# A change to a kernel

A Trainium2 kernel in raw Bass. Each change is traced through the code before it is run; then its result is given, and at the end why.

## The inputs

From the reference program:

~~~python
D_MODEL = 1024
BATCH = 1
SEQ = 128
DEPTH = 2
DEC_BATCH = 1
DEC_SEQ = 256
PAST_LEN = 128
GRID_W = 64
N_HEADS_NA = 8
HEAD_DIM_NA = 64
WIN_H = 8
WIN_W = 16
N_HEADS_MLA = 8
QK_NOPE_DIM = 64
QK_ROPE_DIM = 32
V_HEAD_DIM = 64
Q_LORA_RANK = 256
KV_LORA_RANK = 128
D_NA = N_HEADS_NA * HEAD_DIM_NA
D_MLA = N_HEADS_MLA * V_HEAD_DIM
D_MIX = D_NA + D_MLA
PROJ_SPLITS = (D_NA, 2 * D_NA, 3 * D_NA, 3 * D_NA + Q_LORA_RANK, 3 * D_NA + Q_LORA_RANK + KV_LORA_RANK)
D_IN_PROJ = 3 * D_NA + Q_LORA_RANK + KV_LORA_RANK + QK_ROPE_DIM
N_EXPERTS = 16
N_EXPERT_GROUPS = 4
EXPERTS_PER_GROUP = N_EXPERTS // N_EXPERT_GROUPS
GROUP_SCORE_K = 2
TOP_K = 2
D_EXPERT = 512
ROPE_THETA = 10000.0
RMS_EPS = 1e-6
Q_BLOCK = 128
NA_SCALE = HEAD_DIM_NA ** -0.5
MLA_SCALE = (QK_NOPE_DIM + QK_ROPE_DIM) ** -0.5
kernel_name = 'natten_mla_grouped_moe_prefix_dit'
~~~

The reference program's inputs, by name, type and shape:

~~~text
x_prompt: float32 [1, 128, 1024]
x_sample: float32 [1, 256, 1024]
cache_nat_k: float32 [1, 2, 128, 8, 64]
cache_nat_v: float32 [1, 2, 128, 8, 64]
cache_mla_ckv: float32 [1, 2, 128, 128]
cache_mla_krope: float32 [1, 2, 128, 32]
c: float32 [1, 1024]
c_ctx: float32 [1024]
norm1_g: float32 [2, 1024]
norm2_g: float32 [2, 1024]
w_ada: float32 [2, 1024, 6144]
b_ada: float32 [2, 6144]
w_in: float32 [2, 1024, 1952]
q_norm_g: float32 [2, 256]
w_uq: float32 [2, 256, 768]
kv_norm_g: float32 [2, 128]
w_ukv: float32 [2, 128, 1024]
rpb: float32 [2, 8, 15, 31]
w_out: float32 [2, 1024, 1024]
w_router: float32 [1024, 16]
b_router: float32 [16]
w_gate: float32 [2, 16, 1024, 512]
w_up: float32 [2, 16, 1024, 512]
w_down: float32 [2, 16, 512, 1024]
final_norm_g: float32 [1024]
~~~

## The kernel

This version passes the check below. Parts that the changes do not touch are left out, as marked.

~~~python
import numpy as np
import concourse.bass as bass
from concourse import mybir
from contextlib import ExitStack
P = 128
D = 1024
KD = D // P
CTX, LAT = 128, 256
TOK = CTX + LAT
NT = TOK // P
DEPTH = 2
HEADS, HD = 8, 64
# ... lines 13 to 25 left out
UNITS_E = E_ALL + sum(SPARE)
# ... lines 27 to 29 left out
EPS = 1e-6
NA_SCALE = HD ** -0.5
MLA_SCALE = QKD ** -0.5
SEGS = ((0, CTX, 0), (CTX, TOK, 1))
# ... lines 34 to 37 left out
OUT_DMAS = 4
COND_COLS = 32
MOD_AT = 128
# ... lines 41 to 46 stand in the diff
    def __init__(self, eng, sem):
        self.eng, self.sem, self.n = eng, sem, 0
    def did(self, ins):
        ins.then_inc(self.sem, 1)
        self.n += 1
    def sync(self):
        self.eng.wait_ge(self.sem, self.n)
class Loads:
    def __init__(self):
        self.table, self.holder, self.landed = {}, {}, [0] * NSMALL
    def add(self, key, places, release):
# ... lines 58 to 64 left out
def plan_loads():
    t = Loads()
    for l in range(DEPTH):
# ... lines 68 to 70 left out
        for n, key in enumerate(names):
            b = 2 * (n % 4)
            t.add(key, (b, b + 1), first + n)
        first += len(names)
        u = 0
        for n in (E_ALL,) + SPARE:
            for i in range(n):
# ... lines 78 to 80 left out
                for half in range(2):
                    t.add(("g", l, u, half), (at + 2 * half,), up + half)
                    t.add(("u", l, u, half), (at + 2 * half + 1,), up + half)
                for half in range(2):
                    t.add(("d", l, u, half), (at + 4 + half,), down + half)
# ... lines 86 to 88 left out
def build(nc, a, outs, scratch, h_rows, y_rows):
    f32, i32 = mybir.dt.float32, mybir.dt.int32
    ALU, ACT, AX = mybir.AluOpType, mybir.ActivationFunctionType, mybir.AxisListType
    with ExitStack() as ctx:
# ... lines 93 to 103 left out
        xT = tiles(take(KD * TOK), KD)
        hT_flat = take(KD * TOK)
        hT = tiles(hT_flat, KD)
        wide = take(KD * TOK)
        xn = tiles(wide, KD)
        tokx = tiles(wide, NT)
# ... lines 110 to 112 left out
        qkT = tiles(extra[:, 0:8 * TOK], 8)
        probs_flat = extra[:, 8 * TOK:16 * TOK]
        vtok = tiles(extra[:, 16 * TOK:16 * TOK + NT * D_NA], NT)
        kcT = tiles(extra[:, 16 * TOK + NT * D_NA:16 * TOK + NT * D_NA + 4 * P], 4)
        kc_tok = take(D_NA)
        vc = take(D_NA)
        prob = probs_flat[:, 0:4 * TOK].rearrange("p (u i n) -> p u i n", u=2, i=2)
        probT = probs_flat[:, 4 * TOK:8 * TOK].rearrange("p (u i n) -> p u i n", u=2, i=2)
        rest = tiles(probs_flat[:, 0:NT * REST], NT)
        cqn = tiles(probs_flat[:, 1248:1248 + NT * RANK_Q], NT)
        cqT = tiles(probs_flat[:, 2016:2016 + 2 * TOK], 2)
# ... lines 124 to 127 left out
        latent_flat = take(HEADS * TOK + HEADS * 4 * P + 4 * D_NA)
        qmT = tiles(latent_flat[:, 0:HEADS * TOK], HEADS)
# ... lines 130 to 132 left out
        bias = tiles(bias_flat, HEADS)
# ... lines 134 to 148 left out
        consts = take(C_N)
        ident = consts[:, C_ID:C_ID + P]
        tri = consts[:, C_TRI:C_TRI + P]
        ones = consts[:, C_ONE:C_ONE + P]
        mask = consts[:, C_MASK:C_MASK + GRID]
        cos = tiles(consts[:, C_COS:C_COS + 64], 2)
        sin = tiles(consts[:, C_SIN:C_SIN + 64], 2)
        slot_base = consts[:, C_SLOT:C_SLOT + E_ALL]
# ... lines 157 to 163 stand in the diff
        place_no = consts[:, C_PLACE:C_PLACE + 2 * NT]
        fold = consts[:, C_FOLD:C_FOLD + 8].rearrange("p (g s) -> p g s", g=4)
        sum_groups = consts[:, C_SUM:C_SUM + E_ALL]
        w_r = tiles(take(KD * COND_COLS), KD)
        b_r = take(E_ALL)
        rows = k_out[:, 0:3 * P]
        vec = tiles(take(3 * 66), 3)
        cond = take(16).rearrange("p (k s) -> p k s", k=8)
        cond_e = take(16)
        cond_wide = tiles(take(KD * COND_COLS), KD)
        ada_rows = take(512)
        kvg = tiles(take(2 * P), 2)
        rstd = take(QUART)
        mod = take(96).rearrange("p (c k s) -> p c k s", c=6, k=KD)
        gain = take(32).rearrange("p (n k s) -> p n k s", n=2, k=KD)
        eps = take(1)
        stat = take(6)
        rstat = vec[:, 2, 58:64]
        neg_max = take(4)
        sums = take(8)
# ... lines 184 to 190 stand in the diff
        cmp = work[:, 0:4 * 48]
        group_hot = tiles(take(12), NT)
        cum = [take(E_ALL + 8) for _ in range(2)]
        spare_t = work
        pick = vec[:, 2, 24:24 + 6 * NT]
        w_tok = vec[:, 2, 42:42 + 2 * NT]
        ctl_f = vec[:, 2, 48:50 + sum(SPARE)]
        ctl = ctx.enter_context(nc.sbuf_tensor("ctl", [P, 2 + sum(SPARE)], i32))
        row_i = ctx.enter_context(nc.sbuf_tensor("row_i", [P, 2 * UNITS_E], i32))
        psum = ctx.enter_context(nc.psum_tensor("psum", [P, 8, 512], f32))
        bank = [psum[:, b, :] for b in range(8)]
        def sem(name):
            return ctx.enter_context(nc.semaphore(name))
        consts_in, rows_in, x_in, router_in, pad_in = (sem(n) for n in ("consts_in", "rows_in", "x_in", "router_in", "pad_in"))
        cache_in = sem("cache_in")
        pad_zero, rpb_stored, bias_in, bias_ready, kr_zero = (sem(n) for n in (
            "pad_zero", "rpb_stored", "bias_in", "bias_ready", "kr_zero"))
        x_ps, x_evac = sem("x_ps"), sem("x_evac")
        vec_ps, vec_ready, cond_ready, eps_ready = sem("vec_ps"), sem("vec_ready"), sem("cond_ready"), sem("eps_ready")
        cond_exp = sem("cond_exp")
        cond_zero, ada_ps, ada_rows_ready, fold_ps = sem("cond_zero"), sem("ada_ps"), sem("ada_rows_ready"), sem("fold_ps")
        slot_full = [sem(f"slot_full{i}") for i in range(NSMALL)]
        slot_free = sem("slot_free")
# ... lines 214 to 219 stand in the diff
        score_ps, max_ready, exp_ready, probT_ps, probT_act, probT_dve, o_ps, o_ready = (sem(n) for n in (
            "score_ps", "max_ready", "exp_ready", "probT_ps", "probT_act", "probT_dve", "o_ps", "o_ready"))
        wo_ps, x_updated = sem("wo_ps"), sem("x_updated")
        part_ps, part_rows, htok_ps, htok_ready = sem("part_ps"), sem("part_rows"), sem("htok_ps"), sem("htok_ready")
        logit_ps, logit_exp, hot_ready, rank_ps, routed = (sem(n) for n in (
            "logit_ps", "logit_exp", "hot_ready", "rank_ps", "routed"))
        cum_zero, hots_ready, rows_ps, rows_ready = sem("cum_zero"), sem("hots_ready"), sem("rows_ps"), sem("rows_ready")
        h_stored = sem("h_stored")
        xg_in, y_out = [sem(f"xg_in{i}") for i in range(2)], [sem(f"y_out{i}") for i in range(2)]
        xg_spare, y_spare = [sem(f"xg_spare{i}") for i in range(2 * DEPTH)], [sem(f"y_spare{i}") for i in range(2 * DEPTH)]
        xt_ps, hg_act, hg_dve, gu_ps, tanh_ready, silu_ready, hid_ready = (sem(n) for n in (
            "xt_ps", "hg_act", "hg_dve", "gu_ps", "tanh_ready", "silu_ready", "hid_ready"))
        ht_ps, hidT_ready, down_ps, y_act, y_dve = (sem(n) for n in ("ht_ps", "hidT_ready", "down_ps", "y_act", "y_dve"))
        y_in = [sem(f"y_in{t}") for t in range(NT)]
        y_scaled, y_mixed, scat_ps, scat_done = sem("y_scaled"), sem("y_mixed"), sem("scat_ps"), sem("scat_done")
        act_step, dve_step = sem("act_step"), sem("dve_step")
        out_free, stored_y = sem("out_free"), sem("stored_y")
        stored, y_ready, y_ps = sem("stored"), sem("y_ready"), sem("y_ps")
        block = ctx.enter_context(nc.Block())
        def item_free(eng, l, j):
            prev = j - 4
            s = item_act if j % 2 == 0 else item_dve
            if prev >= 0:
                eng.wait_ge(s, ITEMS // 2 * l + prev // 2 + 1)
        def item_wait(eng, l, j):
            eng.wait_ge(item_act if j % 2 == 0 else item_dve, ITEMS // 2 * l + j // 2 + 1)
# ... lines 246 to 248 left out
        def small(key):
            p = loads.at(key)[0]
            flat = ring[:, p * SMALL:p * SMALL + SMALL] if p < BASE_SMALL else extra[:, (p - BASE_SMALL) * SMALL:(p - BASE_SMALL + 1) * SMALL]
# ... lines 252 to 257 stand in the diff
            return UNITS_E * l + u
        def spares(o):
            first = E_ALL + sum(SPARE[0:o])
# ... lines 261 to 263 left out
        def rows_landed(eng, q):
            l, u = divmod(q, UNITS_E)
            if u < E_ALL:
                eng.wait_ge(xg_in[u % 2], 16 * (E_ALL // 2 * l + u // 2 + 1))
            else:
                o, i = spare_at(u)
                eng.wait_ge(xg_spare[2 * l + o], 16 * (i + 1))
        def y_taken(eng, q):
            l, u = divmod(q, UNITS_E)
            if u < E_ALL:
                n = E_ALL // 2 * l + u // 2
                if n:
                    eng.wait_ge(y_out[u % 2], 16 * n)
                return
            o, i = spare_at(u)
            for p in range(2):
                eng.wait_ge(y_out[p], 8 * E_ALL * (l + 1))
            if o:
                eng.wait_ge(y_spare[2 * l], 16 * SPARE[0])
            if i:
                eng.wait_ge(y_spare[2 * l + o], 16 * i)
        def overflow(eng, o, owned, body):
            used = eng.value_load(ctl[0:1, o:o + 1], min_val=0, max_val=1)
            with eng.If(used > 0):
                body()
            with eng.Else():
                for s, at, share in owned:
                    if at:
                        eng.wait_ge(s, at)
                    eng.sem_inc(s, share)
        @block.sync
        def _(sp):
            sp.dma_start(consts, a["consts"]).then_inc(consts_in, 16)
            sp.dma_start(tokx[:, 0, :], a["x_prompt"][0, :, :]).then_inc(x_in, 16)
            sp.dma_start(tokx[:, 1:3, :], a["x_sample"].rearrange("b (t p) d -> p (b t) d", p=P)).then_inc(x_in, 16)
# ... lines 299 to 305 left out
            def ada_weights(l, j):
                r, i = divmod(j, 4)
# ... lines 308 to 319 left out
            for l in range(DEPTH):
# ... lines 321 to 360 left out
                for t in range(NT):
                    for c, dst in enumerate((y_hi, y_lo)):
                        sp.dma_start(dst[:, t, :], y_rows.ap()[TOK * c + P * t:TOK * c + P * t + P, :]).then_inc(y_in[t], 16)
            for t in range(NT):
                sp.wait_ge(y_ready, t + 1)
                dst = outs[0][0, :, :] if t == 0 else outs[1][0, P * (t - 1):P * t, :]
                sp.dma_start(dst, tokx[:, t, :]).then_inc(stored_y, 16)
            sp.wait_ge(out_free, DEPTH + 1)
            sp.wait_ge(stored_y, 16 * NT)
        @block.gpsimd
        def _(pool):
# ... lines 372 to 378 left out
            for l in range(DEPTH):
# ... lines 380 to 387 left out
            pool.memset(w_r[:, :, :], 0.0).then_inc(kr_zero, 1)
# ... lines 389 to 392 left out
            pool.dma_start(w_r[:, :, 0:E_ALL], a["w_router"].rearrange("(k p) e -> p k e", p=P)).then_inc(router_in, 16)
            pool.dma_start(b_r, a["b_router"].partition_broadcast(P)).then_inc(router_in, 16)
            for l in range(DEPTH):
# ... lines 396 to 403 left out
            def caches(l):
# ... lines 405 to 409 left out
                pool.dma_start(bias, bass.AP(scratch, l * HEADS * pitch + 5 * GRID + WIN_W - P,
                                             [[1, P], [pitch, HEADS], [1, 6 * GRID]])).then_inc(bias_in, 16)
                pool.wait_ge(bias_in, 16 * l + 16)
# ... lines 413 to 418 stand in the diff
                pool.tensor_copy(kmT[HD:QKD, :, :], krT[HD:QKD, :].unsqueeze(1).to_broadcast([ROPE, HEADS, 4 * P])).then_inc(kr_spread, 1)
                item_wait(pool, l, IT_KOUT)
# ... lines 421 to 426 left out
                if l + 1 < DEPTH:
                    caches(l + 1)
                def gather(u):
# ... lines 430 to 438 left out
                    pool.indirect_dma_start(xg[q % 2][0:CAP, :], None, h_rows.ap(),
                                            bass.IndirectOffsetOnAxis(ap=row_i[0:CAP, u:u + 1], axis=0),
                                            bounds_check=TOK - 1, oob_is_err=False).then_inc(landed, 16)
                def scatter(u):
# ... lines 443 to 451 left out
                    pool.indirect_dma_start(y_rows.ap(), bass.IndirectOffsetOnAxis(ap=row_i[0:CAP, UNITS_E + u:UNITS_E + u + 1], axis=0),
                                            y_sb[q % 2][0:CAP, :], None,
                                            bounds_check=2 * TOK - 1, oob_is_err=False).then_inc(taken, 16)
                def experts(units):
                    for i in range(-3, len(units)):
                        if i + 3 < len(units):
                            gather(units[i + 3])
# ... lines 459 to 470 stand in the diff
                    continue
                i = j - lo
                eng.wait_ge(item_ps, ITEMS * l + j + 1)
# ... lines 474 to 478 left out
                if parity == 0:
                    if scale is None:
                        ins = nc.scalar.activation(out, src, ACT.Copy)
                    else:
                        ins = nc.scalar.activation(out, src, ACT.Copy, scale=scale(i))
                    ins.then_inc(item_act, 1)
                else:
                    if scale is None:
                        ins = nc.vector.tensor_copy(out, src)
                    else:
                        ins = nc.vector.tensor_scalar(out, src, scale(i), None, ALU.mult)
                    ins.then_inc(item_dve, 1)
        def copies_latent(eng, l, parity):
            copy_out(eng, l, parity, IT_KOUT, IT_KC, lambda i: k_out)
            copy_out(eng, l, parity, IT_KC, IT_CQT, lambda i: kcT.rearrange("p a b -> p (a b)"))
            copy_out(eng, l, parity, IT_CQT, IT_CKVT, lambda i: cqT[:, i, :], width=TOK,
                     scale=lambda i: vec[:, l, 64 + i:65 + i])
            copy_out(eng, l, parity, IT_CKVT, IT_KRT, lambda i: ckvT)
            copy_out(eng, l, parity, IT_KRT, IT_QM, lambda i: krT[0:QKD, :], parts=QKD)
            copy_out(eng, l, parity, IT_QM, IT_VM, lambda i: qtok[:, i // 2, 512 * (i % 2):512 + 256 * (i % 2)],
                     width=lambda i: 512 - 256 * (i % 2))
        def copies_values(eng, l, parity):
            copy_out(eng, l, parity, IT_VM, IT_KM, lambda i: vm[:, i, :])
            copy_out(eng, l, parity, IT_KM, IT_QMT, lambda i: kmT[0:HD, i, :], parts=HD)
        def copies_q(eng, l, parity):
            copy_out(eng, l, parity, IT_QMT, ITEMS, lambda i: qmT[0:QKD, i, :], width=TOK, parts=QKD, scale=lambda i: MLA_SCALE)
        def copies_qk(eng, l, parity):
# ... lines 506 to 508 left out
            copy_out(eng, l, parity, IT_QK, IT_KOUT, place, width=TOK, scale=lambda i: NA_SCALE if i < 4 else 1.0)
        def unit(u):
            kind, r = divmod(u, 12)
            pair, t = divmod(r, 3)
            return kind, pair, t, (P if t == 0 else TOK)
        @block.tensor
        def _(pe):
            pe.wait_ge(consts_in, 16)
            pe.wait_ge(x_in, 32)
            for k in range(KD):
                if k >= 2:
                    pe.wait_ge(x_evac, k - 1)
                for t in range(NT):
                    ins = nc.tensor.transpose(bank[k % 2][:, P * t:P * t + P], tokx[:, t, P * k:P * k + P], ident)
                ins.then_inc(x_ps, 1)
            pe.wait_ge(rows_in, 16 * 11)
            for i in range(3):
                ins = nc.tensor.transpose(bank[2][:, P * i:P * i + 66], rows[0:66, P * i:P * i + P], ident[0:66, 0:66])
# ... lines 527 to 529 left out
            def loaded(key):
                p, _, full = loads.at(key)
                pe.wait_ge(slot_full[p], full)
# ... lines 533 to 548 stand in the diff
                w = tiles(slot(("ada", l, j)), 2)
                if i == 0:
                    pe.wait_ge(ada_rows_ready, ADA_ROUNDS * l + r)
                for c in range(2):
                    k = 2 * i + c
                    for g in range(4):
                        ins = nc.tensor.matmul(bank[7][COND_COLS * g:COND_COLS * g + COND_COLS, :], cond_wide[:, k, :],
# ... lines 556 to 562 left out
            def ada_fold(l, r):
# ... lines 564 to 566 left out
                for m in range(4):
                    ins = nc.tensor.matmul(out[:, m, :, :], ada_rows[:, P * m:P * m + P], fold, start=True, stop=True)
                ins.then_inc(fold_ps, 1)
            def slots_T(q, frees=False):
# ... lines 571 to 575 left out
                for k in range(KD):
                    ins = nc.tensor.transpose(bank[4 + k // 4][:, CAP * (k % 4):CAP * (k % 4) + CAP], x[:, k, :], ident[0:CAP, 0:CAP])
# ... lines 578 to 611 left out
            def hidden_T(q, frees):
# ... lines 613 to 621 left out
                for c in range(2):
                    ins = nc.tensor.transpose(out[:, c:4:2, MAIN:CAP], gated[q % 2][64:128, F + P * c:F + P * c + P], ident[64:128, 64:128])
# ... lines 624 to 664 left out
            def combine(l):
                for k in range(KD):
                    if k == 0:
                        pe.wait_ge(y_mixed, NT * (l + 1))
                    if k >= 2:
                        pe.wait_ge(scat_done, 8 * l + k - 1)
# ... lines 671 to 679 stand in the diff
                    for j in range(1, ADA_EARLY):
                        ada_piece(0, j)
                    ada_fold(0, 0)
                loaded(("rest", l))
                w = tiles(slot(("rest", l))[:, 0:KD * REST], KD)
                for t in range(NT):
# ... lines 686 to 692 stand in the diff
                release(l, IT_V)
                loaded(("v", l))
                w = tiles(slot(("v", l)), KD)
                for t in range(NT):
                    item_free(pe, l, IT_V + t)
                    for k in range(KD):
                        ins = nc.tensor.matmul(bank[(IT_V + t) % 4][:, :], hT[:, k, P * t:P * t + P], w[:, k, :],
# ... lines 700 to 702 left out
                for half in range(2):
# ... lines 704 to 706 left out
                    for m in range(4):
                        j = IT_QK + 4 * half + m
                        item_free(pe, l, j)
                        for k in range(KD):
                            ins = nc.tensor.matmul(bank[j % 4][:, 0:TOK], w[:, k, P * m:P * m + P], hT[:, k, :],
# ... lines 712 to 717 left out
                for m in range(4):
                    ins = nc.tensor.transpose(bank[IT_KOUT % 4][:, P * m:P * m + P], qkT[:, 4 + m, 0:P], ident)
# ... lines 720 to 722 left out
                for m in range(4):
                    ins = nc.tensor.transpose(bank[IT_KC % 4][:, P * m:P * m + P], kc_tok[:, P * m:P * m + P], ident)
                ins.then_inc(item_ps, 1)
                pe.wait_ge(lora_norm, l + 1)
                for i in range(2):
                    item_free(pe, l, IT_CQT + i)
                    for t in range(NT):
                        ins = nc.tensor.transpose(bank[(IT_CQT + i) % 4][:, P * t:P * t + P], cqn[:, t, P * i:P * i + P], ident)
                    ins.then_inc(item_ps, 1)
                item_free(pe, l, IT_CKVT)
                for m in range(4):
                    ins = nc.tensor.transpose(bank[IT_CKVT % 4][:, P * m:P * m + P], ckvn[:, m, :], ident)
# ... lines 735 to 737 left out
                for m in range(4):
                    ins = nc.tensor.transpose(bank[IT_KRT % 4][0:QKD, P * m:P * m + P], kr[:, m, :], ident)
# ... lines 740 to 834 left out
                for half in range(2):
                    loaded(("out", l, half))
                    w = tiles(slot(("out", l, half)), KD)
                    for m in range(4):
                        c = 4 * half + m
                        if c >= 2:
                            pe.wait_ge(x_updated, 8 * l + c - 1)
                        for k in range(KD):
                            if c == 0:
                                pe.wait_ge(o_ready, UNITS * l + 3 * k + 4)
# ... lines 845 to 859 stand in the diff
                for t in range(NT):
                    ins = nc.tensor.matmul(bank[5][:, E_ALL * t:E_ALL * t + E_ALL], part_logits[:, P * t:P * t + P], sum_groups,
                                           start=True, stop=True)
                ins.then_inc(logit_ps, 1)
                def tokens(t):
                    for half in range(2):
# ... lines 866 to 868 left out
                        for c in range(4):
                            ins = nc.tensor.transpose(bank[j % 4][:, P * c:P * c + P], hT[:, 4 * half + c, P * t:P * t + P], ident)
# ... lines 871 to 876 left out
                nc.tensor.matmul(bank[5][:, 80:112], ones, hot[:, 0:32], start=False, stop=False)
                nc.tensor.matmul(bank[5][:, 96:112], ones, hot[:, 0:16], start=False, stop=True)
                nc.tensor.matmul(bank[5][:, 112:160], ones, hot, start=True, stop=True).then_inc(rank_ps, 1)
# ... lines 880 to 892 left out
                if l + 1 < DEPTH:
                    pe.wait_ge(y_act, UNITS_E * (l + 1))
                    pe.wait_ge(y_dve, UNITS_E * (l + 1))
                    for j in range(ADA_EARLY):
# ... lines 897 to 903 stand in the diff
                    i = 2 * t + half
                    if i >= 2:
                        pe.wait_ge(x_evac, KD + i - 1)
                    for c in range(4):
# ... lines 908 to 933 stand in the diff
            def copy_slots(q):
                act.wait_ge(xt_ps, q + 1)
                nc.scalar.activation(hg[:, 0:4, :], bank[4][:, 0:4 * CAP].rearrange("p (k n) -> p k n", k=4), ACT.Copy).then_inc(hg_act, 1)
            def gate_tanh(q):
# ... lines 938 to 941 left out
                nc.scalar.activation(th, two_banks(b)[0:64, 0:768], ACT.Tanh, scale=0.5).then_inc(tanh_ready, 1)
            def hidden_copy(q):
                act.wait_ge(ht_ps, q + 1)
                nc.scalar.activation(hidT, bank[6][:, 0:4 * CAP].rearrange("p (c n) -> p c n", c=4), ACT.Copy).then_inc(hidT_ready, 1)
            def y_copy(q):
# ... lines 947 to 949 left out
                nc.scalar.activation(y[0:MAIN, 0:512], bank[6][0:MAIN, :], ACT.Copy)
                for j in range(2):
                    ins = nc.scalar.activation(y[MAIN:CAP, 256 * j:256 * j + 256], bank[7][TAIL * j:TAIL * j + TAIL, 0:256], ACT.Copy)
# ... lines 953 to 963 left out
                hidden_copy(unit_of(l, units[-1]))
                y_copy(unit_of(l, units[-1]))
# ... lines 966 to 973 stand in the diff
                modulate(l, 0)
                copy_out(act, l, 0, IT_REST, IT_V, lambda i: rest[:, i, :], width=REST)
                copy_out(act, l, 0, IT_V, IT_QK, lambda i: vtok[:, i, :])
                for t in range(NT):
                    item_wait(act, l, IT_REST + t)
                    nc.scalar.activation(cqn[:, t, :], rest[:, t, 0:RANK_Q], ACT.Square, accum_out=stat[:, t:t + 1])
                    ckt = 0 if t == 0 else t + 1
                    st.did(nc.scalar.activation(ckvn[:, ckt, :], rest[:, t, RANK_Q:RANK_Q + RANK_KV], ACT.Square,
                                                accum_out=stat[:, 3 + t:4 + t]))
# ... lines 983 to 988 stand in the diff
                copies_q(act, l, 0)
                def exps(u):
# ... lines 991 to 994 left out
                    for i in range(2):
                        c = 2 * (u % 2) + i
                        ins = nc.scalar.activation(prob[:, u % 2, i, 0:n], bank[c][:, 0:n], ACT.Exp,
                                                   bias=neg_max[:, c:c + 1],
                                                   accum_out=sums[:, 2 * (u % 4) + i:2 * (u % 4) + i + 1])
                    ins.then_inc(exp_ready, 1)
                def outputs(w):
                    kind, pair, t, n = unit(w)
                    act.wait_ge(o_ps, UNITS * l + w + 1)
                    nc.scalar.activation(hT[:, 4 * kind + pair, P * t:P * t + P], bank[6][:, 0:P], ACT.Copy).then_inc(o_ready, 1)
                exps(0)
                exps(1)
                for u in range(UNITS):
# ... lines 1008 to 1011 left out
                    nc.scalar.activation(probT[:, u % 2, 0, 0:n], bank[4][:, 0:n], ACT.Copy).then_inc(probT_act, 1)
                    if u + 2 < UNITS:
                        exps(u + 2)
                    if u >= 1:
                        outputs(u - 1)
# ... lines 1017 to 1023 stand in the diff
                act.wait_ge(fold_ps, ADA_ROUNDS * (l + 1))
                nc.scalar.activation(part_logits, bank[7][:, 0:TOK], ACT.Copy).then_inc(part_rows, 1)
                act.wait_ge(logit_ps, l + 1)
                nc.scalar.activation(rt[:, 0, :], bank[5][:, 0:48], ACT.Exp, scale=-1.0).then_inc(logit_exp, 1)
                for j in range(2 * NT):
                    act.wait_ge(htok_ps, 2 * NT * l + j + 1)
                    nc.scalar.activation(htok[:, j // 2, 512 * (j % 2):512 * (j % 2) + 512], bank[j % 4], ACT.Copy).then_inc(htok_ready, 1)
                    if j % 2:
# ... lines 1032 to 1039 left out
                    overflow(act, o, owned, lambda: experts(l, spares(o)))
                if l + 1 < DEPTH:
                    copy_rows(l + 1, 0)
# ... lines 1043 to 1049 stand in the diff
                if i == 0:
# ... lines 1051 to 1057 stand in the diff
            v.memset(eps, EPS).then_inc(eps_ready, 1)
            v.memset(cond_wide, 0.0).then_inc(cond_zero, 1)
            for k in range(KD):
                dve.wait_ge(x_ps, k + 1)
# ... lines 1062 to 1067 stand in the diff
            dve.wait_ge(cum_zero, 2)
            dve.wait_ge(cond_exp, 1)
            st.did(v.tensor_scalar(cond_e, cond_e, 1.0, None, ALU.add))
            st.sync()
            st.did(v.reciprocal(cond_e, cond_e))
            st.sync()
            v.tensor_tensor(cond.rearrange("p k s -> p s k"), vec[:, 2, 0:16].rearrange("p (s k) -> p s k", s=2),
                            cond_e.rearrange("p (s k) -> p s k", s=2), ALU.mult).then_inc(cond_ready, 1)
# ... lines 1076 to 1091 stand in the diff
                v.tensor_scalar(hT[:, k, 0:CTX], xn[:, k, 0:CTX], gain[:, i, k, 0:1], mod[:, 3 * i, k, 0:1], ALU.mult,
# ... lines 1093 to 1109 stand in the diff
                s = sin[:, t - 1, :].rearrange("p (a b f) -> p a b f", a=2, b=2)
                swapped = rope_t[:, 0:heads * ROPE].rearrange("p (h a b f) -> p h a b f", h=heads, a=2, b=2)
                xv = x.rearrange("p h (a b f) -> p h a b f", a=2, b=2)
                for b in range(2):
                    for ax in range(2):
                        st.did(v.tensor_tensor(swapped[:, :, ax, b, :], xv[:, :, ax, 1 - b, :],
                                               s[:, ax, b, :].unsqueeze(1).to_broadcast([P, heads, 8]), ALU.mult))
                st.sync()
                st.did(v.tensor_tensor(x, x, c, ALU.mult))
                st.sync()
                st.did(v.tensor_tensor(x, x, rope_t[:, 0:heads * ROPE].rearrange("p (h f) -> p h f", h=heads), ALU.add))
            def ranks(s, n, width, out):
                cv = cmp[:, 0:4 * n * width].rearrange("p (j g e) -> p j g e", j=width, g=n)
                for j in range(width):
                    if j:
                        st.did(v.tensor_tensor(cv[:, j, :, 0:j], s[:, :, j:j + 1].to_broadcast([P, n, j]), s[:, :, 0:j], ALU.is_gt))
                    st.did(v.tensor_tensor(cv[:, j, :, j:width], s[:, :, j:j + 1].to_broadcast([P, n, width - j]), s[:, :, j:width], ALU.is_ge))
                st.sync()
                st.did(v.tensor_reduce(out, cmp[:, 0:width * n * width].rearrange("p (j r) -> p r j", j=width), AX.X, ALU.add))
                st.sync()
            def route(l):
# ... lines 1131 to 1135 left out
                def do(ins):
                    st.did(ins)
                    st.sync()
                def rows4(x):
                    return x.rearrange("p (g e) -> p g e", e=4)
                def over(x):
                    return x.unsqueeze(1).to_broadcast([P, NT, E_ALL])
                do(v.tensor_scalar(e1, e1, 1.0, None, ALU.add))
                do(v.reciprocal(aff, e1))
                do(v.tensor_tensor(tiles(sel, NT), tiles(aff, NT), over(b_r), ALU.add))
                ranks(rows4(sel), 12, 4, rank)
                do(v.tensor_scalar(chosen, rank, 2.5, None, ALU.is_lt))
                do(v.tensor_tensor(tmp, sel, chosen, ALU.mult))
                do(v.tensor_reduce(gs, rows4(tmp), AX.X, ALU.add))
                ranks(rows4(gs), NT, 4, grank)
                do(v.tensor_scalar(group_hot, rows4(grank), 1.5, None, ALU.is_lt))
                v.tensor_tensor(rows4(chosen), rows4(chosen), group_hot.rearrange("p t g -> p (t g)").unsqueeze(2).to_broadcast([P, 12, 4]),
                                ALU.mult).then_inc(hot_ready, 1)
                dve.wait_ge(hot_ready, l + 1)
                do(v.tensor_tensor(tmp, aff, chosen, ALU.mult))
                do(v.tensor_reduce(den, tiles(tmp, NT), AX.X, ALU.add))
                do(v.reciprocal(den, den))
                do(v.tensor_tensor(tiles(wgt, NT), tiles(tmp, NT), den.unsqueeze(2).to_broadcast([P, NT, E_ALL]), ALU.mult))
# ... lines 1159 to 1206 left out
                v.scalar_tensor_tensor(row_i[0:CAP, :], found, -1.0, absent, ALU.add, ALU.add).then_inc(rows_ready, 1)
# ... lines 1208 to 1225 left out
            def gate(q):
# ... lines 1227 to 1230 left out
                v.scalar_tensor_tensor(silu, th, 1.0, g2[0:64, 0:768], ALU.add, ALU.mult).then_inc(silu_ready, 1)
# ... lines 1232 to 1234 left out
                v.scalar_tensor_tensor(gated[q % 2][64:128, :], silu, 0.5, g2[64:128, 0:768], ALU.mult, ALU.mult).then_inc(hid_ready, 1)
# ... lines 1236 to 1252 left out
            def combine(l):
                for t in range(NT):
                    dve.wait_ge(y_scaled, NT * l + t + 1)
                    v.scalar_tensor_tensor(y_hi[:, t, :], y_lo[:, t, :], w_tok[:, NT + t:NT + t + 1], y_hi[:, t, :], ALU.mult,
                                           ALU.add).then_inc(y_mixed, 1)
                for k in range(KD):
# ... lines 1259 to 1262 left out
                    ins.then_inc(scat_done, 1)
# ... lines 1264 to 1268 left out
            def gains(l, i):
                g = vec[:, l, 48 + 8 * i:56 + 8 * i]
                st.sync()
                v.scalar_tensor_tensor(gain[:, i, :, :], mod[:, 1 + 3 * i, :, :], 1.0, g.unsqueeze(2).to_broadcast([P, KD, 2]),
                                       ALU.add, ALU.mult).then_inc(mod_ready, 1)
            dve.wait_ge(router_in, 64)
            for l in range(DEPTH):
                dve.wait_ge(out_free, l + 1)
                if l == 0:
# ... lines 1278 to 1283 left out
                    dve.wait_ge(mod_ready, 1)
# ... lines 1285 to 1317 left out
                def maxes(u):
# ... lines 1319 to 1322 left out
                    if kind == 0 and t > 0:
                        at = GRID * (2 - 2 * (t - 1))
                        v.tensor_tensor(s2[:, :, P:TOK], s2[:, :, P:TOK], bias[:, 2 * pair:2 * pair + 2, at:at + LAT],
                                        ALU.add).then_inc(bias_added, 1)
                        dve.wait_ge(bias_added, 8 * l + 2 * pair + t)
                    v.tensor_reduce(neg_max[:, c:c + 2], s2[:, :, 0:n], AX.X, ALU.max, negate=True).then_inc(max_ready, 1)
                def diagonals(u):
# ... lines 1330 to 1332 left out
                    st.did(v.reciprocal(rsum[:, c:c + 2], sums[:, cs:cs + 2]))
                    st.sync()
                    for i in range(2):
                        ins = v.tensor_scalar(diag[:, u % 2, i, :], rev if kind == 0 else ident, rsum[:, c + i:c + i + 1], None, ALU.mult)
# ... lines 1337 to 1352 left out
                dve.wait_ge(mod_ready, 2 * l + 2)
                for k in range(KD):
                    dve.wait_ge(wo_ps, 8 * l + k + 1)
                    for lo, hi, s in SEGS:
                        ins = v.scalar_tensor_tensor(xT[:, k, lo:hi], bank[4 + k % 2][:, lo:hi], mod[:, 2, k, s:s + 1], xT[:, k, lo:hi],
                                                     ALU.mult, ALU.add)
                    ins.then_inc(x_updated, 1)
                dve.wait_ge(x_updated, 8 * l + 8)
# ... lines 1361 to 1368 left out
                if l + 1 < DEPTH:
# ... lines 1370 to 1373 left out
                dve.wait_ge(scat_done, 8 * l + 8)
            final_norm()
# ... lines 1376 to 1382 stand in the diff
        "norm2_g", "w_ada", "b_ada", "w_in", "q_norm_g", "w_uq", "kv_norm_g", "w_ukv", "rpb", "w_out", "w_router",
        "b_router", "w_gate", "w_up", "w_down", "final_norm_g"]
_OUTS = [(1, CTX, D), (1, LAT, D), (1, DEPTH, CTX, HEADS, HD), (1, DEPTH, CTX, HEADS, HD), (1, DEPTH, CTX, RANK_KV),
         (1, DEPTH, CTX, ROPE)]
def _constants():
    c = np.zeros((P, C_N), np.float32)
    c[:, C_ID:C_ID + P] = np.eye(P)
    c[:, C_TRI:C_TRI + P] = np.triu(np.ones((P, P)), 1)
# ... lines 1391 to 1413 left out
    c[:, C_J:C_J + sum(SPARE)] = np.arange(sum(SPARE))
    for g in range(4):
        c[COND_COLS * g, C_BLK + g] = 1.0
        for s in range(2):
            c[COND_COLS * g + s, C_FOLD + 2 * g + s] = 1.0
        for e in range(E_ALL):
            c[COND_COLS * g + e, C_SUM + e] = 1.0
    return c
def kernel(**inputs):
# ... lines 1423 to 1428 left out
    args = {n: nc.dram_tensor("in_" + n, arrays["in_" + n].shape, f32, kind="ExternalInput").ap() for n in _INS + ["consts"]}
    outs = [nc.dram_tensor(f"out_{i}", shape, f32, kind="ExternalOutput").ap() for i, shape in enumerate(_OUTS)]
    scratch = nc.dram_tensor("bias_padded", (DEPTH * HEADS, RPB_ROWS * GRID), f32, kind="Internal")
# ... lines 1432 to 1436 left out
~~~

## The check

Each version is built for the chip and then run in the instruction-level simulator with its race detector on. The run must end, and the outputs must be finite and agree with the reference within bounds. A version can fail by a data race, a semaphore race, a deadlock, NaN or inf, wrong values, a read of memory that it has not written, or a refusal by the build. The simulator fills memory that was never written with NaN and refuses most reads of bytes that still belong to an earlier tile.

## Change 1, to the kernel above

~~~diff
--- before.py
+++ after.py
@@ -41,6 +41,7 @@
 ADA_PIECES = 12
 ADA_ROUNDS = 3
 QUART = TOK // 4
+POOL_LAT = (3, 6)
 C_ID, C_TRI, C_ONE, C_REV, C_MASK, C_COS, C_SIN, C_FOLD, C_SUM, C_SLOT, C_E, C_J, C_BLK, C_STEP, C_IOTA, C_TOKEN, C_PLACE, C_N = (
     0, 128, 256, 384, 512, 576, 640, 704, 712, 728, 744, 760, 768, 772, 797, 893, 899, 905)
 class Steps:
@@ -157,7 +158,6 @@
         e_idx = consts[:, C_E:C_E + E_ALL]
         j_idx = consts[:, C_J:C_J + sum(SPARE)]
         rev = consts[:, C_REV:C_REV + P]
-        quarter = consts[:, C_BLK:C_BLK + 4]
         steps = consts[:, C_STEP:C_STEP + UNITS_E + 1]
         iota = consts[:, C_IOTA:C_IOTA + CAP]
         token_no = consts[:, C_TOKEN:C_TOKEN + 2 * NT]
@@ -184,7 +184,8 @@
         rsum = take(4)
         rope_t = ada_rows[:, 0:256]
         part_logits = ada_rows[:, 0:TOK]
-        rstd_wide = ada_rows[:, 0:TOK]
+        eps_wide = vec[:, 2, 64:65]
+        warm = vec[:, 2, 65:66]
         pad = bias_flat[:, 0:RPB_ROWS * GRID]
         rt = tiles(take(10 * 48), 10)
         work = take(2 * sum(SPARE) * E_ALL)
@@ -214,6 +215,7 @@
         mod_ready = sem("mod_ready")
         sq_ready, ss_ps, std_ready, rstd_ready, rstd_ps, xn_ready, h_lat, h_ctx = (sem(n) for n in (
             "sq_ready", "ss_ps", "std_ready", "rstd_ready", "rstd_ps", "xn_ready", "h_lat", "h_ctx"))
+        h_lat_pool, eps_wide_ready = sem("h_lat_pool"), sem("eps_wide_ready")
         item_ps, item_act, item_dve = sem("item_ps"), sem("item_act"), sem("item_dve")
         lora_stat, lora_norm, kr_ready, q_roped, kr_spread = (sem(n) for n in ("lora_stat", "lora_norm", "kr_ready", "q_roped", "kr_spread"))
         bias_added, diag_ready = sem("bias_added"), sem("diag_ready")
@@ -252,6 +254,18 @@
             return tiles(flat, 2 if key[0] == "d" else 4)
         def freed_before(l, u):
             return (ADA_PIECES + 8) * (l + 1) + 4 * (UNITS_E * l + u)
+        def squares(n):
+            return xn if n % 2 else hT
+        def quarters(x):
+            return x.rearrange("p (g n) -> p g n", g=4)
+        def lat_wait(eng, n, k):
+            if n == 0:
+                eng.wait_ge(h_lat, k + 1)
+            elif k in POOL_LAT:
+                eng.wait_ge(h_lat_pool, len(POOL_LAT) * (n - 1) + POOL_LAT.index(k) + 1)
+            else:
+                before = sum(1 for j in range(k) if j not in POOL_LAT)
+                eng.wait_ge(h_lat, KD + (KD - len(POOL_LAT)) * (n - 1) + before + 1)
         def two_banks(b):
             return psum[:, b:b + 2, :].rearrange("p a n -> p (a n)")
         def unit_of(l, u):
@@ -413,6 +427,16 @@
                 b4 = bias.rearrange("p h (j c) -> p (h j) c", c=GRID)
                 pool.tensor_tensor(b4, b4, mask.unsqueeze(1).to_broadcast([P, HEADS * 6, GRID]), ALU.add).then_inc(bias_ready, 1)
                 pool.wait_ge(bias_ready, l + 1)
+            def modulate(n):
+                l, i = divmod(n, 2)
+                pool.wait_ge(mod_ready, n + 1)
+                for k in range(KD):
+                    pool.wait_ge(xn_ready, KD * n + k + 1)
+                    if k in POOL_LAT:
+                        pool.tensor_scalar(hT[:, k, CTX:TOK], xn[:, k, CTX:TOK], gain[:, i, k, 1:2], mod[:, 3 * i, k, 1:2], ALU.mult,
+                                           ALU.add).then_inc(h_lat_pool, 1)
+                    pool.tensor_scalar(hT[:, k, 0:CTX], xn[:, k, 0:CTX], gain[:, i, k, 0:1], mod[:, 3 * i, k, 0:1], ALU.mult,
+                                       ALU.add).then_inc(h_ctx, 1)
             caches(0)
             for l in range(DEPTH):
                 item_wait(pool, l, IT_KRT)
@@ -459,12 +483,15 @@
                         if i >= 1:
                             scatter(units[i - 1])
                     scatter(units[-1])
+                modulate(2 * l + 1)
                 pool.wait_ge(rows_ready, l + 1)
                 pool.wait_ge(h_stored, 16 * NT * (l + 1))
                 experts(list(range(E_ALL)))
                 pool.wait_ge(routed, l + 1)
                 for o in range(len(SPARE)):
                     overflow(pool, o, [], lambda: experts(spares(o)))
+                if l + 1 < DEPTH:
+                    modulate(2 * l + 2)
         def copy_out(eng, l, parity, lo, hi, dst, width=512, parts=P, scale=None, after=None):
             for j in range(lo, hi):
                 if j % 2 != parity:
@@ -533,16 +560,19 @@
             def release(l, items):
                 pe.wait_ge(item_ps, ITEMS * l + items)
                 pe.sem_inc(slot_free, 1)
-            def norm_sums(n):
-                for k in range(KD):
-                    pe.wait_ge(sq_ready, KD * n + k + 1)
-                    for g in range(4):
-                        ins = nc.tensor.matmul(bank[4][32 * g:32 * g + 32, 0:QUART], ones[:, 0:32], hT[:, k, QUART * g:QUART * g + QUART],
-                                               start=(k == 0), stop=(k == KD - 1))
-                ins.then_inc(ss_ps, 1)
+            def norm_sum(n, k):
+                pe.wait_ge(sq_ready, KD * n + k + 1)
+                for g in range(4):
+                    ins = nc.tensor.matmul(bank[6][32 * g:32 * g + 32, 256:256 + QUART], ones[:, 0:32],
+                                           squares(n)[:, k, QUART * g:QUART * g + QUART], start=(k == 0), stop=(k == KD - 1))
+                if k == KD - 1:
+                    ins.then_inc(ss_ps, 1)
             def norm_spread(n):
                 pe.wait_ge(rstd_ready, n + 1)
-                nc.tensor.matmul(bank[4][:, P:P + TOK], ones, rstd_wide, start=True, stop=True).then_inc(rstd_ps, 1)
+                for g in range(4):
+                    r = slice(32 * g, 32 * g + 32)
+                    ins = nc.tensor.matmul(bank[g][:, 0:QUART], ones[r, :], rstd[r, :], start=True, stop=True)
+                ins.then_inc(rstd_ps, 1)
             def ada_piece(l, j):
                 loaded(("ada", l, j))
                 r, i = divmod(j, 4)
@@ -671,9 +701,14 @@
                     for t in range(NT):
                         ins = nc.tensor.transpose(bank[k % 2][:, P * t:P * t + P], y_hi[:, t, P * k:P * k + P], ident)
                     ins.then_inc(scat_ps, 1)
+                    if k >= 2:
+                        norm_sum(2 * l + 2, k - 2)
+                for k in range(KD - 2, KD):
+                    norm_sum(2 * l + 2, k)
             for l in range(DEPTH):
-                norm_sums(2 * l)
                 if l == 0:
+                    for k in range(KD):
+                        norm_sum(0, k)
                     ada_piece(0, 0)
                 norm_spread(2 * l)
                 if l == 0:
@@ -686,7 +721,10 @@
                     item_free(pe, l, IT_REST + t)
                     for k in range(KD):
                         if t < 2:
-                            pe.wait_ge(h_ctx if t == 0 else h_lat, 2 * KD * l + k + 1)
+                            if t == 0:
+                                pe.wait_ge(h_ctx, 2 * KD * l + k + 1)
+                            else:
+                                lat_wait(pe, 2 * l, k)
                         ins = nc.tensor.matmul(bank[(IT_REST + t) % 4][:, 0:REST], hT[:, k, P * t:P * t + P], w[:, k, :],
                                                start=(k == 0), stop=(k == KD - 1))
                     ins.then_inc(item_ps, 1)
@@ -845,15 +883,16 @@
                             ins = nc.tensor.matmul(bank[4 + c % 2][:, 0:TOK], w[:, k, P * m:P * m + P], hT[:, k, :],
                                                    start=(k == 0), stop=(k == KD - 1))
                         ins.then_inc(wo_ps, 1)
+                        if c >= 1:
+                            norm_sum(2 * l + 1, c - 1)
                     pe.wait_ge(wo_ps, 8 * l + 4 * half + 4)
                     pe.sem_inc(slot_free, 1)
-                pe.wait_ge(x_updated, 8 * l + 8)
-                norm_sums(2 * l + 1)
+                norm_sum(2 * l + 1, KD - 1)
                 norm_spread(2 * l + 1)
                 for k in range(KD):
                     g = COND_COLS * (k % 4)
                     pe.wait_ge(h_ctx, 2 * KD * l + KD + k + 1)
-                    pe.wait_ge(h_lat, 2 * KD * l + KD + k + 1)
+                    lat_wait(pe, 2 * l + 1, k)
                     ins = nc.tensor.matmul(bank[7][g:g + COND_COLS, 0:TOK], w_r[:, k, :], hT[:, k, :], start=(k < 4), stop=(k >= 4))
                 ins.then_inc(part_ps, 1)
                 pe.wait_ge(part_rows, l + 1)
@@ -897,7 +936,6 @@
                         ada_piece(l + 1, j)
                     ada_fold(l + 1, 0)
                 combine(l)
-            norm_sums(2 * DEPTH)
             norm_spread(2 * DEPTH)
             for t in range(NT):
                 for half in range(2):
@@ -908,26 +946,38 @@
                         k = 4 * half + c
                         if t == 0:
                             pe.wait_ge(h_ctx, 2 * KD * DEPTH + k + 1)
-                        ins = nc.tensor.transpose(bank[i % 2][:, P * c:P * c + P], hT[:, k, P * t:P * t + P], ident)
+                        ins = nc.tensor.transpose(bank[4 + i % 2][:, P * c:P * c + P], hT[:, k, P * t:P * t + P], ident)
                     ins.then_inc(y_ps, 1)
         @block.scalar
         def _(act):
             act.wait_ge(vec_ready, 1)
             nc.scalar.activation(cond_e, vec[:, 2, 0:16], ACT.Exp, scale=-1.0).then_inc(cond_exp, 1)
             act.wait_ge(eps_ready, 1)
+            act.wait_ge(eps_wide_ready, 1)
             act.wait_ge(x_evac, KD)
+            def load_table(func):
+                nc.scalar.activation(warm, eps, func)
             def copy_rows(l, r):
                 act.wait_ge(ada_ps, ADA_ROUNDS * l + r + 1)
                 act.wait_ge(fold_ps, ADA_ROUNDS * l + r)
                 nc.scalar.activation(ada_rows, bank[7], ACT.Copy).then_inc(ada_rows_ready, 1)
             def norm(n):
+                load_table(ACT.Sqrt)
                 for k in range(KD):
-                    nc.scalar.activation(hT[:, k, :], xT[:, k, :], ACT.Square).then_inc(sq_ready, 1)
+                    if n % 2:
+                        act.wait_ge(x_updated, 8 * (n // 2) + k + 1)
+                    elif n:
+                        act.wait_ge(scat_done, 8 * (n // 2 - 1) + k + 1)
+                    nc.scalar.activation(squares(n)[:, k, :], xT[:, k, :], ACT.Square).then_inc(sq_ready, 1)
                 act.wait_ge(ss_ps, n + 1)
-                nc.scalar.activation(rstd, bank[4][:, 0:QUART], ACT.Sqrt, bias=eps, scale=1.0 / D).then_inc(std_ready, 1)
+                nc.scalar.activation(rstd, bank[6][:, 256:256 + QUART], ACT.Sqrt, bias=eps_wide, scale=1024.0 / D).then_inc(std_ready, 1)
+                if n % 2:
+                    load_table(ACT.Exp)
             def modulate(l, i):
                 act.wait_ge(mod_ready, 2 * l + 1 + i)
                 for k in range(KD):
+                    if 2 * l + i and k in POOL_LAT:
+                        continue
                     act.wait_ge(xn_ready, 2 * KD * l + KD * i + k + 1)
                     nc.scalar.activation(hT[:, k, CTX:TOK], xn[:, k, CTX:TOK], ACT.Identity, bias=mod[:, 3 * i, k, 1:2],
                                          scale=gain[:, i, k, 1:2]).then_inc(h_lat, 1)
@@ -966,8 +1016,6 @@
             st = Steps(act, act_step)
             for l in range(DEPTH):
                 act.wait_ge(out_free, l + 1)
-                if l:
-                    act.wait_ge(scat_done, 8 * l)
                 norm(2 * l)
                 if l == 0:
                     copy_rows(0, 0)
@@ -983,6 +1031,7 @@
                 st.sync()
                 nc.scalar.activation(rstat[:, 0:3], stat[:, 0:3], ACT.Sqrt, bias=eps, scale=1.0 / RANK_Q)
                 nc.scalar.activation(rstat[:, 3:6], stat[:, 3:6], ACT.Sqrt, bias=eps, scale=1.0 / RANK_KV).then_inc(lora_stat, 1)
+                load_table(ACT.Exp)
                 copies_qk(act, l, 0)
                 copies_latent(act, l, 0)
                 copies_values(act, l, 0)
@@ -1017,7 +1066,6 @@
                     if u == 9 or u == 21:
                         copy_rows(l, 1 + u // 12)
                 outputs(UNITS - 1)
-                act.wait_ge(x_updated, 8 * l + 8)
                 norm(2 * l + 1)
                 modulate(l, 1)
                 act.wait_ge(part_ps, l + 1)
@@ -1043,7 +1091,6 @@
                 for t in range(NT):
                     act.wait_ge(y_in[t], 32 * (l + 1))
                     nc.scalar.activation(y_hi[:, t, :], y_hi[:, t, :], ACT.Copy, scale=w_tok[:, t:t + 1]).then_inc(y_scaled, 1)
-            act.wait_ge(scat_done, 8 * DEPTH)
             norm(2 * DEPTH)
             for i in range(0, 2 * NT, 2):
                 act.wait_ge(y_ps, i + 1)
@@ -1051,7 +1098,7 @@
                     act.wait_ge(h_ctx, 2 * KD * DEPTH + KD)
                 if i >= 1:
                     act.wait_ge(x_evac, KD + i)
-                nc.scalar.activation(tokx[:, i // 2, 0:512], bank[0], ACT.Copy).then_inc(x_evac, 1)
+                nc.scalar.activation(tokx[:, i // 2, 0:512], bank[4], ACT.Copy).then_inc(x_evac, 1)
         @block.vector
         def _(dve):
             v = nc.vector
@@ -1062,6 +1109,8 @@
                 v.tensor_copy(xT[:, k, :], bank[k % 2][:, 0:TOK]).then_inc(x_evac, 1)
             dve.wait_ge(vec_ps, 1)
             v.tensor_copy(vec, bank[2][:, 0:3 * P].rearrange("p (a b) -> p a b", a=3)[:, :, 0:66]).then_inc(vec_ready, 1)
+            dve.wait_ge(vec_ready, 1)
+            v.memset(eps_wide, 1024.0 * EPS).then_inc(eps_wide_ready, 1)
             st = Steps(dve, dve_step)
             for i in range(2):
                 v.memset(cum[i][:, 0:8], 0.0).then_inc(cum_zero, 1)
@@ -1076,16 +1125,13 @@
             dve.wait_ge(cond_zero, 1)
             dve.wait_ge(cond_ready, 1)
             v.tensor_copy(cond_wide[:, :, 0:2], cond).then_inc(cond_ready, 1)
-            spread_rstd = bank[4][:, P:P + TOK]
+            spread_rstd = psum[:, 0:4, 0:QUART]
             def norm_scale(n):
                 dve.wait_ge(std_ready, n + 1)
-                st.did(v.reciprocal(rstd, rstd))
-                st.sync()
-                v.tensor_tensor(rstd_wide.rearrange("p (g n) -> p g n", g=4), rstd.unsqueeze(1).to_broadcast([P, 4, QUART]),
-                                quarter.unsqueeze(2).to_broadcast([P, 4, QUART]), ALU.mult).then_inc(rstd_ready, 1)
+                v.reciprocal(rstd, rstd).then_inc(rstd_ready, 1)
                 dve.wait_ge(rstd_ps, n + 1)
             def normalize(n, k):
-                v.tensor_tensor(xn[:, k, :], xT[:, k, :], spread_rstd, ALU.mult).then_inc(xn_ready, 1)
+                v.tensor_tensor(quarters(xn[:, k, :]), quarters(xT[:, k, :]), spread_rstd, ALU.mult).then_inc(xn_ready, 1)
             def modulate(n, k):
                 dve.wait_ge(xn_ready, KD * n + k + 1)
                 i = n % 2
@@ -1093,17 +1139,13 @@
                                 ALU.add).then_inc(h_ctx, 1)
             def norm(n):
                 norm_scale(n)
-                dve.wait_ge(mod_ready, n + 1)
-                for k in range(KD + 1):
-                    if k < KD:
-                        normalize(n, k)
-                    if k >= 1:
-                        modulate(n, k - 1)
+                for k in range(KD):
+                    normalize(n, k)
             def final_norm():
                 n = 2 * DEPTH
                 norm_scale(n)
                 for k in range(KD):
-                    v.scalar_tensor_tensor(hT[:, k, :], xT[:, k, :], vec[:, 2, 16 + k:17 + k], spread_rstd, ALU.mult,
+                    v.scalar_tensor_tensor(quarters(hT[:, k, :]), quarters(xT[:, k, :]), vec[:, 2, 16 + k:17 + k], spread_rstd, ALU.mult,
                                            ALU.mult).then_inc(h_ctx, 1)
             def rope(x, t, heads):
                 c = cos[:, t - 1, :].unsqueeze(1).to_broadcast([P, heads, ROPE])
@@ -1376,7 +1418,7 @@
             for i in range(1, 2 * NT, 2):
                 dve.wait_ge(y_ps, i + 1)
                 dve.wait_ge(x_evac, KD + i)
-                v.tensor_copy(tokx[:, i // 2, 512:1024], bank[1]).then_inc(x_evac, 1)
+                v.tensor_copy(tokx[:, i // 2, 512:1024], bank[5]).then_inc(x_evac, 1)
                 dve.wait_ge(x_evac, KD + i + 1)
                 dve.sem_inc(y_ready, 1)
 _INS = ["x_prompt", "x_sample", "cache_nat_k", "cache_nat_v", "cache_mla_ckv", "cache_mla_krope", "c", "c_ctx", "norm1_g",
~~~

### Trace

1. The diff in order.
- `POOL_LAT = (3, 6)` is added.
- `quarter` and `rstd_wide` go. `eps_wide` is vec[:, 2, 64:65] and `warm` is vec[:, 2, 65:66].
- Semaphores `h_lat_pool` and `eps_wide_ready` are added.
- Helpers `squares`, `quarters` and `lat_wait` are added. Odd norms square into xn, even ones into hT.
- Pool gets `modulate(n)` for n = 1, 2, 3, incrementing h_ctx and, for k = 3 and 6, h_lat_pool.
- `norm_sum(n, k)` writes bank 6, columns 256:352, and is interleaved with the output projection and `combine`.
- `norm_spread` writes 96 columns into each of banks 0 to 3, instead of bank 4.
- PE waits for the latent half go through `lat_wait`. Final transposes move to banks 4 and 5.
- ACT gets `load_table`, per-k waits on x_updated or scat_done, and skips k = 3 and 6 for n > 0.
- DVE sets eps_wide, drops the wide product, reads `psum[:, 0:4, 0:QUART]`, and `norm` only normalizes.

2. Do the new vec columns overlap anything? vec is 3 x 66. ctl_f is 48:58, since C_J to C_BLK is 8 columns, and rstat is 58:64. Columns 64 and 65 of row 2 are outside all printed views. The vec copy precedes the memset through `dve.wait_ge(vec_ready, 1)`. ACT waits vec_ready before it writes warm, and waits eps_wide_ready before the norms. The names are written before they are read.

3. Is the scaling right? The scale is 1024.0 / D = 1 and the bias is 1024·EPS, so std is 32·sqrt(mean + eps). The reciprocal is r/32. In `norm_spread`, 32 identical rows of partitions 32g to 32g+31 are summed by ones, which gives r. Token quarter g lies in bank g, and `quarters` splits 384 as 4 x 96. Values agree. The four row tiles start at 0, 32, 64 and 96 and write different banks, which satisfies what the Trainium skill's PSUM page says: different row tiles must not access one bank together.

4. Does bank 6 collide in `norm_sum`? For n = 1, sq_ready comes from ACT after `outputs(UNITS - 1)` on its FIFO queue, so ACT's last read of bank 6 is past. The projection itself uses banks 4 and 5, so the open group in bank 6 is not cleared by it. In `combine`, y_mixed follows y_in, which follows the stores of y and so the copies out of bank 6; the transposes there use banks 0 and 1. Start is on k = 0 per quadrant, stop on k = 7. ACT's Sqrt waits ss_ps. These accesses are ordered.

5. Do the square buffers conflict? For n = 1, ACT writes xn[:, k] after x_updated k+1. PE reads all eight before ss_ps. DVE overwrites xn only after std_ready and rstd_ps. For n = 2 the squares are in hT; Pool and ACT modulate hT only after xn_ready, which follows rstd_ps, which follows PE's reads. The chain covers both.

6. Counts. `lat_wait(n=1, k=0)` gives 8 + 0 + 0 + 1 = 9, and k = 7 gives 8 + 5 + 1 = 14, matching six ACT increments. For n = 2, k = 0 it is 15. h_lat_pool for n = 2, k = 3 is 2 + 0 + 1 = 3. Pool's h_ctx for n = 1 runs 9 to 16, n = 2 runs 17 to 24, n = 3 runs 25 to 32, and the final norm starts at 33 = 2·8·2 + 1. All agree.

7. Pool's new work: the input and the output are SBUF fp32, with [P,1] scalars. Each k waits xn_ready. `modulate(1)` stands before rows_ready, on which the routing depends in turn, so this position does not block itself. The waits inside `caches` and the layer-0 DVE branch are partly left out and not judged.

8. Who else uses banks 0 to 3 while DVE reads `spread_rstd`? DVE's `norm(2)` is `norm_scale(2)` and then eight `v.tensor_tensor(..., spread_rstd, ALU.mult)`. Every one reads columns 0:96 of banks 0, 1, 2 and 3. Each signals xn_ready on its own: 17 for k = 0, up to 24 for k = 7.

9. For n = 1, PE goes to bank 7 next and waits for all eight h_ctx before part_ps; banks `j % 4` are written by `tokens` only later. All normalizes are then past. For n = 4, the final transposes write banks 4 and 5, clear of DVE's reads. These two users are separated.

10. For n = 2, PE at l = 1 does `norm_spread(2)`, skips the l == 0 branch, does `loaded(("rest", 1))` and enters t = 0. `item_free(pe, 1, IT_REST)` waits only if j - 4 >= 0. The rest items are first, since `release(l, IT_V)` after three of them waits item_ps for IT_V, so IT_REST = 0 and prev = -4: no wait. Then k = 0 waits `h_ctx, 2*KD*1 + 0 + 1` = 17 and issues a matmul with start=True to `bank[0][:, 0:REST]`, which covers columns 0:96.

11. What does h_ctx = 17 prove? Pool makes it after mod_ready 3 and xn_ready 17. xn_ready 17 is only normalize(2, 0). mod_ready 3 comes from `gains` on DVE; the old `norm(2)` waited for it on DVE itself, so gains stands ahead of norm(2) in that queue. Nothing therefore holds h_ctx 17 until normalize(2, 7). PE's k = 0 write of bank 0 is unordered with DVE's reads of bank 0 for k = 1 to 7.

12. Does a later wait repair it? At k = 1 PE waits 18, after normalize(2, 1), but k = 0 has already been written. PE's t = 1 writes bank 1 after all of t = 0, whose k = 7 wait needs normalize(2, 7), so banks 1 and 2 are closed. Bank 0 remains open. Before the change the spread was in bank 4, away from the items. The PSUM page states that two engines on one bank and quadrant collide even at reads against writes, and the chip does not arbitrate. The overwritten bank 0 would also spoil tokens 0 to 95 for later k.

13. Layer 0: h_ctx 1 there depends on DVE's own modulate, whose neighbours are partly left out; it is not needed for the verdict.

14. Forecast: the missing order between PE's first rest matmul of layer 1 in bank 0 and DVE's remaining normalizes is in the code on every schedule, and the detector should report it before any output comparison. Wrong values would be its consequence. No deadlock, build refusal or unwritten read was found. A data race is expected.

Verdict before the run: it fails with a data race (chance of passing: 6 in 100).

### Result

The version failed with a data race.

~~~text
PsumBankConflict: PSUM bank conflict (core 0): PE WRITE(psum) and the earlier DVE READ(psum) both use PSUM bank 0, partitions 0-31, and nothing orders them: the earlier instruction is DVE instruction #444 and engine PE is only synchronized with DVE instructions through #439.
Prior Instruction I-11718 : DVE TensorTensor out=[dt.float32@arena_set+24448:[[53144, 128], [1, 384]]] in=[dt.float32@arena_set+18304:[[53144, 128], [1, 384]], dt.float32@psum_set:[[4096, 128], [512, 4], [1, 96]]] op=AluOpType.mult  update:S[xn_ready]++1
Current Instruction I-5594 :  PE Matmult wait:S[h_ctx]>=17 out=[dt.float32@psum_set:[[4096, 128], [1, 416]]] in=[dt.float32@arena_set:[[53144, 128], [1, 416]], dt.float32@arena_set+19456:[[53144, 128], [1, 128]]] start_tensor_calc=True stop_tensor_calc=False tile_size=(128, 128) tile_position=(0, 0) 
~~~

## Trying a fix

Steps 10 to 12 found this fault. PE's bank 0 matmul waits only for h_ctx 17, which proves normalize(2, 0); DVE #444, a later `spread_rstd` read, is beyond the #439 that PE knows. PE needs xn_ready 24 before its first rest write; steps 9 and 12 show the other printed users closed.

~~~diff
--- before.py
+++ after.py
@@ -717,4 +717,5 @@
                     ada_fold(0, 0)
                 loaded(("rest", l))
+                pe.wait_ge(xn_ready, KD * (2 * l + 1))
                 w = tiles(slot(("rest", l))[:, 0:KD * REST], KD)
                 for t in range(NT):
~~~

The wait asks for 8 in layer 0 and 24 in layer 1, so all eight DVE reads of banks 0 to 3 precede the rest writes. DVE needs only the spread already issued, and the layer 0 fold is also ahead of the wait, so a deadlock is unlikely. Each t = 0 item already needs all eight normalizes through h_ctx. The main risk is a second fault later in layer 1 or at the final norm, hidden so far. Chance of passing: 77 in 100.

The patched version passed the check.

The run confirms that the patch removes the reported conflict and that the count completes in both layers; the patched version was not run on a chip. It cures the fault: every rest matmul of t = 0 writes bank 0, so all eight reads must come first. It gives up the overlap of that item's early k with the later normalizes. The layer 0 forecast rests partly on left-out lines.

## Why change 1 failed

The deciding rule is that two engines on one PSUM bank and quadrant need an order between them, whichever bytes they touch. The Trainium skill's PSUM page states it, and the check applies it. The failing version's parent kept the spread in `bank[4][:, P:P + TOK]`, away from the rest items, so the per-k `h_ctx` waits were enough.

On a chip the order matters in two ways. Accesses that coincide raise `PSUM_COLLISION` and return wrong reads. Without a collision, a rest matmul that writes columns 0:96 of bank 0 before a later normalize reads them replaces the spread, and that normalize scales tokens 0 to 95 by wrong values.

The trace in hindsight. The forecast was right, and by the real cause. Steps 10 and 11 decided it. The message confirms the wait value, the bank and the engine pair, and its output width of 416 covers columns 0:96.

Step 11 placed `gains` ahead of `norm(2)` by inference from the old wait, as the call lines are left out; the reported race agrees. Step 10 inferred IT_REST = 0; the message settles that IT_REST % 4 = 0, which is all that the bank number needs. Step 7 words one dependence the wrong way round: `rows_ready` is incremented in the routing, and the routing needs what `modulate(1)` writes. Its conclusion, that this position does not block itself, holds. Step 13 left layer 0 open; the patched version keeps the spread in banks 0 to 3 in every norm, and its wait for `xn_ready` stands in layer 0 too, where the DVE branch is partly unprinted.

To carry over. When a PSUM operand that is read several times moves to new banks, check that the next access to each bank and quadrant by another engine is ordered after the last of those reads. A signal for one finished piece proves only the reads that come before it, whichever engine sends it.
